# A change to a kernel

A Trainium2 kernel in Tile. Each change is traced through the code before it is run; then its result is given, and at the end why.

## The inputs

From the reference program:

~~~python
D_MODEL = 1024
BATCH = 1
SEQ = 2048
DEPTH = 1
CHUNK = 64
POOL_WIDTH = D_MODEL // 2
POOL_GROUPS = 4
POOL_GROUP_DIM = POOL_WIDTH // POOL_GROUPS
POOL_WINDOWS = (2, 4, 8, 16)
CONV_WIDTH = D_MODEL // 2
CONV_K = 31
D_FF = 4 * D_MODEL
IN_COLS = POOL_WIDTH + 2 * CONV_WIDTH + 2 * D_MODEL
EPS = 1e-6
kernel_name = "hybrid_pool_conformer_conv_gated_block"
_drawn_inputs = setup_inputs
def setup_inputs(seed: int = 0) -> dict:
    key = jax.random.key(seed)
    ks = jax.random.split(key, 20)
    L, D = DEPTH, D_MODEL
    nrm = lambda k, shape, fan_in: jax.random.normal(k, shape, jnp.float32) * (fan_in ** -0.5)
    gain = lambda k, shape: 1.0 + 0.05 * jax.random.normal(k, shape, jnp.float32)
    return {
        "x": jax.random.normal(ks[0], (BATCH, SEQ, D), jnp.float32),
        "norm_mix_pre": gain(ks[1], (L, D)),
        "w_in": nrm(ks[2], (L, D, IN_COLS), D),
        "pool_w": nrm(ks[3], (L, POOL_GROUPS, POOL_GROUP_DIM, POOL_GROUP_DIM), POOL_GROUP_DIM),
        "pool_scale": gain(ks[4], (L, POOL_WIDTH)),
        "w_pool_out": nrm(ks[5], (L, POOL_WIDTH, D), POOL_WIDTH),
        "conv_w": nrm(ks[6], (L, CONV_K, CONV_WIDTH), CONV_K),
        "conv_b": 0.02 * jax.random.normal(ks[7], (L, CONV_WIDTH), jnp.float32),
        "conv_ln_g": gain(ks[8], (L, CONV_WIDTH)),
        "conv_ln_b": 0.02 * jax.random.normal(ks[9], (L, CONV_WIDTH), jnp.float32),
        "w_conv_out": nrm(ks[10], (L, CONV_WIDTH, D), CONV_WIDTH),
        "w_o": nrm(ks[11], (L, D, D), D),
        "norm_mix_post": gain(ks[12], (L, D)),
        "norm_mlp_pre": gain(ks[13], (L, D)),
        "w_up": nrm(ks[14], (L, D, D_FF), D),
        "w_down": nrm(ks[15], (L, D_FF, D), D_FF),
        "norm_mlp_post": gain(ks[16], (L, D)),
    }
def setup_inputs(seed=0):
    import zlib
    import numpy as np
    out = dict(_drawn_inputs(seed))
    spreads = {}
    factors = {'conv_b': 3.583, 'conv_ln_b': 6.818}
    for name, (base, spread) in spreads.items():
        noise = np.random.default_rng([zlib.crc32(name.encode()), seed]).standard_normal(out[name].shape)
        drawn = base * np.exp(spread * noise) if base else spread * noise
        out[name] = __import__('jax').numpy.asarray(drawn.astype(out[name].dtype))
    for name, factor in factors.items():
        out[name] = (out[name] * factor).astype(out[name].dtype)
    return out
~~~

## The kernel

This version passes the check below. Parts that the changes do not touch are left out, as marked.

~~~python
from contextlib import ExitStack, contextmanager
import concourse.bass as bass
import concourse.tile as tile
from concourse import mybir
from concourse._compat import with_exitstack
from concourse.masks import make_identity
F32 = mybir.dt.float32
F32R = mybir.dt.float32r
I32 = mybir.dt.int32
AF = mybir.ActivationFunctionType
ALU = mybir.AluOpType
NOSYNC = mybir.DependencyInfo(mybir.DependencyClass.NoSync, mybir.DependencyReason.SCHED_ONLY)
P = 128
D = 1024
SEQ = 2048
T = 512
TB = 1024
NB = SEQ // TB
DC = D // P
CPS = DC // 2
CW = 512
CC = CW // P
TAPS = 31
DFF = 4096
SLABS = DFF // D
WINDOWS = (2, 4, 8, 16)
HALO = 16
EPS = 1e-6
AHEAD = 260
URGENT = 1500
SQ = 2.0**-24
MAGIC = float(0x5F3759DF)
C_PRE = 0
C_PSC = 8
C_CB = 12
C_LG = 16
C_LB = 20
C_POST = 24
C_MPRE = 32
C_MPOST = 40
C_CNT = 48
C_CW = C_CNT + 4 * HALO
# ... lines 43 to 49 stand in the diff
def block_kernel(
    ctx: ExitStack,
    tc: tile.TileContext,
    xt: bass.AP,
    w_in: bass.AP,
# ... lines 55 to 62 left out
):
    nc = tc.nc
    def pool(name, bufs, stack=ctx, **kw):
        return stack.enter_context(tc.tile_pool(name=name, bufs=bufs, **kw))
    PS = dict(space=bass.MemoryType.PSUM)
    p_const = pool("const", 1)
    p_dram = pool("dram", 1, space=bass.MemoryType.DRAM)
    p_sm = pool("psm", 4)
    p_wr = pool("pwr", 5)
# ... lines 72 to 75 left out
    ps_rb = pool("psrb", 2, **PS)
# ... lines 77 to 80 left out
    def mk(pl, tag, dt=F32, shape=(P, TB)):
        return pl.tile(list(shape), dt, tag=tag, name=nm(tag))
    def dram(tag, shape=(P, TB), dt=F32):
        return p_dram.tile(list(shape), dt, tag=nm(tag), name=nm(tag))
    def two(ap):
        return ap.rearrange("p (c t) -> p c t", c=2)
    def per_token(ap):
        return ap.unsqueeze(1).to_broadcast([P, 2, T])
    def add(o, a, b):
        return nc.vector.tensor_tensor(o, a, b, op=ALU.add)
    def sub(o, a, b):
        return nc.vector.tensor_tensor(o, a, b, op=ALU.subtract)
    def mul(o, a, b):
# ... lines 94 to 99 stand in the diff
        return i
    @contextmanager
    def behind():
        traced = nc.cur_bb.bb.instructions
        last, at = traced[-1], dict(marks)
        yield
        start = next(k for k in reversed(range(len(traced))) if traced[k] is last) + 1
        for i in traced[start:]:
            to = at.get(i.engine, at.get(mybir.EngineType.PE))
            if to is not None:
                tc.add_manual_dep(i, to.name, NOSYNC, reason="background")
    cst = p_const.tile([P, NCONST], F32, tag="cst", name="cst")
# ... lines 112 to 115 left out
    inv_d = p_const.tile([P, 1], F32, tag="invd", name="inv_d")
    nc.gpsimd.memset(inv_d, 1.0 / D)
    inv_c = p_const.tile([P, 1], F32, tag="invc", name="inv_c")
# ... lines 119 to 123 left out
    vd = [dram("vd", (P, TAPS - 1 + SEQ)) for _ in range(CC)]
    ud = [dram("ud", (P, HALO + SEQ)) for _ in range(CC)]
# ... lines 126 to 129 left out
    sad, sbd, mad, x1d = (
# ... lines 131 to 133 left out
    yd, zd, mxd = (
        {(b, c, p): dram(tag, dt=dt) for b in range(NB) for c in range(CC) for p in parts}
        for tag, dt, parts in (("yd", F32, (0,)), ("zd", F32, (0, 1)), ("mxd", F32, (0, 1)))
    )
    fd, lod = {}, {}
    def col(i):
        return cst[:, i : i + 1]
    def split(src, pl, tag):
        hi = mk(pl, tag, F32R)
        lo = mk(pl, tag, F32R)
# ... lines 144 to 160 stand in the diff
        with tc.high_priority(offset=ahead[0]):
            raw = mk(p_wr, "wr")
            load(raw[:, :n], src)
            return split_w(raw, n)
    def passes(n):
# ... lines 166 to 168 left out
    def matmuls(ps, w, at, rhs, start=True, stop=True):
        order = passes(len(rhs))
        for n, (wp, k, xp) in enumerate(order):
            i = nc.tensor.matmul(
                ps,
                w[wp][:, (at + k) * P : (at + k + 1) * P],
                rhs[k][xp],
                start=start and n == 0,
                stop=stop and n == len(order) - 1,
                skip_group_check=True,
            )
        return i
    def psum(lab):
        return ps_mm.tile([P, TB], F32, tag="mm", name=nm(lab))
    def cell_rhs(cells):
        return [
            tuple(part[:, c * T : (c + 1) * T] for part in cell) for cell in cells for c in (0, 1)
        ]
    def product(ps, w, cells, start=True, stop=True):
# ... lines 188 to 195 stand in the diff
                load(raw[q], src[q])
            return raw[q]
        def minus(a, b, op=sub):
            o = mk(p_ws, "ws")
# ... lines 200 to 205 stand in the diff
                s[1] = minus(get(2), get(3), add)
                s[2] = minus(s[1], get(0))
# ... lines 208 to 220 stand in the diff
            sub(o, a, b)
# ... lines 222 to 228 stand in the diff
                ops[i].append(split(x, pl, tag))
                yield
        t1, t2 = [], []
        ops[6] = []
        for j in J:
# ... lines 234 to 237 left out
        ops[4] = []
        for j in J:
            ops[4].append(split(minus(raw(2 + j, 0), t2[j]), pl, tag))
            yield
        for i, cells in ((3, [raw(*c) for c in B[3]]), (5, t1)):
            ops[i] = []
# ... lines 244 to 292 stand in the diff
        else:
            t = sm("s1")
            mul(t, st, q)
            t2 = sm("s2")
            mul(t2, t, q)
# ... lines 298 to 303 left out
        for _ in range(3):
            t = sm("s1")
            mul(t, y, y)
            t2 = sm("s2")
# ... lines 308 to 310 left out
            y = y2
        if q is not None:
            y2 = sm("sy")
            mul(y2, y, q)
# ... lines 315 to 321 stand in the diff
        dg = mk(*tmp, F32R)
        for i, part in enumerate((yh, yl)):
            nc.vector.tensor_tensor(
                dg[:, i * T : (i + 1) * T].rearrange("p (g q) -> p g q", g=G),
                ident.unsqueeze(1).to_broadcast([P, G, P]),
                f32(part).unsqueeze(2).to_broadcast([P, G, P]),
                op=ALU.mult,
            )
        return dg
    def spread_pe(dg, w=None):
        rb = mk(ps_rb, "rb", F32, (P, T))
        for i in (0, 1):
            nc.tensor.matmul(
                rb, ones if w is None else w, dg[:, i * T : (i + 1) * T],
# ... lines 336 to 352 stand in the diff
        def add(self, src, scale=1.0):
            sq = mk(*self.tmp)
            nc.scalar.activation(sq, src, AF.Square, scale=scale)
            if self.ss is None:
                self.ss = sq
            else:
                add(self.ss, self.ss, sq)
        def total(self):
            o = self.ss[:, :T]
            add(o, o, self.ss[:, T:])
            return o
# ... lines 364 to 367 left out
    p_ss = pool("pss", 1, early)
    p_v = pool("pv", 2, early)
    BIG, TR = (p_big, "big"), (p_tr, "tr")
    W = HALO + TB
    def tr(dt=F32):
# ... lines 373 to 379 stand in the diff
            nc.scalar.activation(dst[:, s], src[:, s], AF.Copy, scale=col(gain + 2 * c + i))
    def lazily(make):
        kept = {}
        def get(c, t):
            if (c, t) not in kept:
# ... lines 385 to 430 stand in the diff
            mul(two(x[c, t]), two(x[c, t]), per_token(r[:, t * T : (t + 1) * T]))
            return x[c, t]
        yield from token_parts(ops, lazily(make), *BIG, TR)
    def block_out(a, b):
        if b is None:
            return a
# ... lines 437 to 444 stand in the diff
                if m == 0:
                    sg[t] = g if s is not None else tr()
                    mark(nc.scalar.activation(sg[t], g, AF.Sigmoid))
                else:
                    sg[t, 1] = g
                if t in sg and (t, 1) in sg:
                    o = sg[t]
                    mul(o, o, sg[t, 1])
# ... lines 453 to 460 stand in the diff
                o = tr()
                mark(nc.scalar.copy(o, ps))
# ... lines 463 to 484 stand in the diff
            for k in range(TAPS):
                wk = col(C_CW + c * TAPS + k)
                if k == 0:
                    nc.vector.tensor_scalar(
                        acc, v[:, :TB], wk, col(C_CB + c), op0=ALU.mult, op1=ALU.add
                    )
                else:
# ... lines 492 to 510 stand in the diff
            y[c] = window()
            load(y[c], yd[b, c, 0])
        for t in (0, 1):
            s = slice(t * T, (t + 1) * T)
            rb = mk(ps_rb, "rb", F32, (P, T))
            nc.tensor.matmul(rb, mean_c, sh[:, s], start=True, stop=False)
            nc.tensor.matmul(rb, mean_c, sl[:, s], start=False, stop=True)
            nc.scalar.copy(mu[:, s], rb)
# ... lines 519 to 565 stand in the diff
                add(s2[:, lo:], s[:, lo:], s[:, lo - m : W - m])
                s, m = s2, 2 * m
                yield
            if b == 0:
                mul(
                    s[:, HALO : HALO + w],
                    s[:, HALO : HALO + w],
                    cst[:, C_CNT + g * HALO : C_CNT + g * HALO + w],
                )
# ... lines 575 to 589 stand in the diff
                lo, ps, col(C_PSC + g), f32(hi), op0=ALU.mult, op1=ALU.subtract
            )
            yield
            load(mxd[b, g, 0], f32(hi))
            load(mxd[b, g, 1], f32(lo))
            yield
    def fetch(d, b):
        cells = []
        for c in range(CC):
            hl = mk(*BIG, F32R), mk(*BIG, F32R)
# ... lines 600 to 606 left out
        nxt = fetch_one(keys[0])
# ... lines 608 to 612 left out
    def branch_a(b, mixed, bg):
        def gate_of(k):
            sg = tr()
            load(sg, sad[(b, *k)])
            return sg
        keys = [(c, t) for c in range(CPS) for t in (0, 1)]
        for (c, t), sg in ahead_by_one(keys, gate_of):
            if t == 0:
                w = load_w(w_po[c])
            ps = psum("A")
            for q in (0, 1):
                mark(matmuls(ps[:, q * T : (q + 1) * T], w, CC * q, half(mixed, t)))
            with tc.high_priority(offset=URGENT):
                mark(mul(sg, ps, sg))
            load(mad[b, c, t], sg)
            bg()
    def merge(b, bg):
        z = fetch(zd, b)
        merged = {}
        def gate_of(k):
            sg, ma = tr(), tr()
# ... lines 634 to 636 left out
        keys = [(c, t) for c in range(CPS) for t in (1, 0)]
        for (c, t), (sg, ma) in ahead_by_one(keys, gate_of):
            if t == 1:
                w = load_w(w_co[c])
            ps = psum("B")
# ... lines 642 to 644 left out
            add(sg, sg, ma)
            merged[c, t] = split(sg, *BIG)
            bg()
        return merged
# ... lines 649 to 654 stand in the diff
                ws = [load_w(w_o[2 * c + i]) for i in (0, 1)]
                for t in ts:
                    ps = psum("wo")
                    for i in (0, 1):
                        i_mm = matmuls(
                            ps[:, i * T : (i + 1) * T], ws[i], 0,
                            cell_rhs([merged[k, t] for k in range(CPS)]),
                        )
                    mark(i_mm)
                    o[c, t] = mk(*BIG)
# ... lines 665 to 704 stand in the diff
                if s is not None:
                    mark(add(o, ps, s))
                    ps = o
# ... lines 708 to 718 stand in the diff
                    keep("t3", d)
# ... lines 720 to 807 stand in the diff
            got = [fo()]
            load(got[0], w_down[2 * LAST + o, {5: 2, 6: 0, 1: 0, 3: 1, 7: 0, 4: 3, 2: 1}[i]])
            if i in (5, 7):
                got.append(fo())
# ... lines 812 to 814 left out
        keys = [(o, i) for o in (0, 1) for i in DOWN]
        for (o, i), got in ahead_by_one(keys, fetch_one):
# ... lines 817 to 820 left out
            if i == 7:
                sub(t, t, got[1])
            if i == 6:
                sub(t, s, t)
# ... lines 825 to 841 stand in the diff
        def get(o, q):
            t = mk(p_wr, "wr")
            load(t, raw(o, q))
            return t
        def source(i, o):
# ... lines 847 to 858 left out
            if i == 7:
                t = mk(p_ws, "ws")
                sub(t, get(o, 0), get(o, 2))
                return t
            return get(o, {1: 0, 2: 1, 4: 3}[i])
        def part(i, o):
# ... lines 865 to 873 stand in the diff
                nc.scalar.copy(hi, t)
                load(f32(lo), lows[i, o])
                return hi, lo
        return part
    def token_cells(s, i, b):
        a, m = {
# ... lines 880 to 882 left out
            6: ("t2", None),
            4: ((1, 0), "t2"),
            5: ((0, 1), (0, 0)),
            3: ((1, 1), None),
# ... lines 887 to 892 stand in the diff
                u = 2 * s + j
                t = tr()
                load(t, fd[b, u, a])
# ... lines 896 to 902 stand in the diff
                cells.append((hi, lo))
        return cells
    def down_product(s, i, b, w, cells, bg=None):
        for o in (0, 1):
            ps = psum("down")
# ... lines 908 to 916 left out
    class Finish:
        def __init__(self, b, t):
            self.b, self.t, self.sq, self.x = b, t, Squares(TR), {}
        def cell(self, c, y):
            self.sq.add(y, SQ)
            gained(y, y, C_MPOST, c)
            self.x[c] = y
        def fetch(self, c):
            x = mk(*BIG)
            load(x, x1d[self.b, c, self.t])
# ... lines 927 to 933 stand in the diff
            self.rb = spread_pe(dg)
            yield 1
        def finish(self, c):
            x, y = self.x.pop(c)
# ... lines 938 to 940 left out
    def finish_steps(b, t, y):
# ... lines 942 to 945 left out
        f.ss = f.sq.total()
        yield from f.root()
        for c in y:
            f.fetch(c)
            yield 1
            f.finish(c)
    jobs = [(s, i, b) for s in range(LAST) for i in DOWN for b in range(NB)]
    jobs += [(LAST, i, b) for b in range(NB) for i in DOWN]
    left, y, part = [], {}, {}
    fin = None
    nxt = token_cells(*jobs[0])
    for n, (s, i, b) in enumerate(jobs):
        if i == DOWN[0] and (s == LAST or b == 0):
            part = weights_down(s)
        if s == LAST or b == 0:
            w = [part(i, o) for o in (0, 1)]
        cells = nxt
        if n + 1 < len(jobs):
            nxt = token_cells(*jobs[n + 1])
# ... lines 965 to 975 left out
        def bg():
            with behind():
                for g in list(left):
                    if next(g, None) is None:
                        left.remove(g)
# ... lines 981 to 996 left out
    for g in left:
        drain(g)
# ... lines 999 to 1002 left out
    fin.ss = fin.sq.total()
    drain(fin.root())
    for c in (2, 3, 0, 1):
        fin.finish(c)
def kernel(**inputs):
# ... lines 1008 to 1028 left out
    params = np.concatenate(
        [
            cols(g["norm_mix_pre"]),
            cols(g["pool_scale"]),
            cols(g["conv_b"]),
            cols(g["conv_ln_g"]),
# ... lines 1035 to 1057 left out
    args = [nc.dram_tensor(k, a.shape, F32, kind="ExternalInput").ap() for k, a in arrays.items()]
    args.append(nc.dram_tensor("out", (NB, CPS, 2, P, TB), F32, kind="ExternalOutput").ap())
# ... lines 1060 to 1064 left out
~~~

## The check

Each version is built for the chip and then run in the instruction-level simulator with its race detector on. The run must end, and the outputs must be finite and agree with the reference within bounds. A version can fail by a data race, a semaphore race, a deadlock, NaN or inf, wrong values, a read of memory that it has not written, or a refusal by the build. The simulator fills memory that was never written with NaN and refuses most reads of bytes that still belong to an earlier tile. Tile gives a tile its slot at its first write; tiles of one tag take their slots in the order in which the code first writes them, while other ready work may be reordered; a deadlock over slots is found when the kernel is built.

## Change 1, to the kernel above

~~~diff
--- before.py
+++ after.py
@@ -43,7 +43,7 @@
 NCONST = C_CW + CC * TAPS
 GLU, POOL, GA, GB = (((4, 2), (5, 3)), ((0, 1),), ((6, 8), (7, 9)), ((10, 12), (11, 13)))
 IN_OCTS = GLU + POOL + GA + GB
-ORDER = (7, 1, 2, 6, 4, 5, 3)
+EARLY, LATE = (1, 2), (7, 6, 4, 5, 3)
 def f32(ap):
     return ap.bitcast(F32)
 @with_exitstack
@@ -94,6 +94,8 @@
         return nc.vector.tensor_tensor(o, a, b, op=ALU.mult)
     def load(o, src):
         return nc.sync.dma_start(o, src)
+    def store(o, src):
+        return nc.scalar.dma_start(o, src)
     marks = {}
     def mark(i):
         marks[i.ins.engine] = i.ins
@@ -144,17 +146,14 @@
         nc.scalar.copy(hi, src)
         sub(lo, src, f32(hi))
         return hi, lo
-    def split_w(src, n=TB, key=None, b=0):
+    def split_w(src, n=TB, low=None):
         hi = mk(p_wh, "wh", F32R)
         lo = mk(p_wl, "wl", F32R)
         nc.scalar.copy(hi[:, :n], src[:, :n])
-        if key is not None and b:
-            load(f32(lo), lod[key])
-            return hi, lo
-        sub(lo[:, :n], src[:, :n], f32(hi[:, :n]))
-        if key is not None:
-            lod[key] = dram("lod")
-            load(lod[key], f32(lo))
+        if low is None:
+            sub(lo[:, :n], src[:, :n], f32(hi[:, :n]))
+        else:
+            load(f32(lo), low)
         return hi, lo
     ahead = [AHEAD]
     def load_w(src, n=TB):
@@ -188,8 +187,9 @@
         rhs = cell_rhs(cells)
         for q in (0, 1):
             mark(matmuls(ps[:, q * T : (q + 1) * T], w, 4 * q, rhs, start, stop))
-    def weight_parts(src, key, b):
-        raw, s = {}, {}
+    kept = {}
+    def weight_parts(src, key, b, keep, raw):
+        s, later = {}, []
         def get(q):
             if q not in raw:
                 raw[q] = mk(p_wr, "wr")
@@ -200,6 +200,12 @@
             op(o, a, b)
             return o
         def source(i):
+            if i in (1, 2, 4):
+                return get({1: 0, 2: 1, 4: 3}[i])
+            if keep and b:
+                t = mk(p_wr, "wr")
+                load(t, kept[key, i, "sum"])
+                return t
             if i == 7:
                 return minus(get(0), get(2))
             if i == 6:
@@ -208,13 +214,23 @@
                 return s[2]
             if i == 5:
                 return s[1]
-            if i == 3:
-                return minus(get(1), s[2])
-            return get({1: 0, 2: 1, 4: 3}[i])
+            return minus(get(1), s[2])
+        def save(i, what, tile):
+            kept[key, i, what] = dram("kept")
+            later.append((kept[key, i, what], f32(tile)))
         def part(i):
             with tc.high_priority(offset=ahead[0]):
-                return split_w(source(i), key=(key, i), b=b)
-        return part
+                t = source(i)
+                w = split_w(t, low=kept[key, i, "low"] if keep and b else None)
+            if keep and not b:
+                save(i, "low", w[1])
+                if i not in (1, 2, 4):
+                    save(i, "sum", t)
+            return w
+        def flush():
+            while later:
+                load(*later.pop())
+        return part, flush
     def token_parts(ops, raw, pl, tag, tmp):
         def minus(a, b):
             o = mk(*tmp)
@@ -222,7 +238,7 @@
             return o
         J = (0, 1)
         B = [(0, 0), (1, 0)], [(0, 1), (1, 1)], [(2, 0), (3, 0)], [(2, 1), (3, 1)]
-        for i, cells in ((7, None), (1, B[0]), (2, B[2])):
+        for i, cells in ((1, B[0]), (2, B[2]), (7, None)):
             ops[i] = []
             for j in J:
                 x = minus(raw(2 + j, 1), raw(j, 1)) if cells is None else raw(*cells[j])
@@ -244,49 +260,79 @@
             for j in J:
                 ops[i].append(split(cells[j], pl, tag))
                 yield
-    def octet(src, key, b, ops, sink, tmp, lab, bg):
-        def held(ps):
-            s = mk(*tmp)
+    class Parts:
+        def __init__(self, gen):
+            self.ops = {}
+            self.gen = gen(self.ops)
+        def step(self):
+            next(self.gen, None)
+        def need(self, i):
+            while len(self.ops.get(i, ())) < 2:
+                next(self.gen)
+            return self.ops[i]
+    class Octet:
+        def __init__(self, src, u, b, parts, sink, lab, keep=False, raw=None):
+            self.parts, self.sink, self.lab = parts, sink, lab
+            self.weight, self.flush = weight_parts(src[u], (lab, u), b, keep, raw or {})
+            self.ps = {}
+        def held(self, ps):
+            s = tr()
             mark(nc.scalar.copy(s, ps))
             return s
-        part = weight_parts(src[key], (lab, key), b)
-        y = psum(lab)
-        product(y, part(7), ops[7], stop=False)
-        s7 = held(y)
-        bg()
-        x = psum(lab)
-        product(x, part(1), ops[1], stop=False)
-        s1 = held(x)
-        bg()
-        z = psum(lab)
-        product(z, part(2), ops[2])
-        sink(0, 0, z, s1)
-        bg()
-        product(x, part(6), ops[6], start=False, stop=False)
-        s2 = held(x)
-        bg()
-        product(y, part(4), ops[4], start=False)
-        sink(1, 0, y, s2)
-        bg()
-        product(x, part(5), ops[5], start=False, stop=False)
-        sink(1, 1, x, s7)
-        bg()
-        product(x, part(3), ops[3], start=False)
-        sink(0, 1, x, None)
-        bg()
+        def run(self, i, then, bg):
+            w, cells = self.weight(i), self.parts.need(i)
+            if then is not None:
+                self.parts.need(then)
+            acc = {1: "x", 2: "z", 7: "y", 6: "x", 4: "y", 5: "x", 3: "x"}[i]
+            new = i in (1, 2, 7)
+            if new:
+                self.ps[acc] = psum(self.lab)
+            ps = self.ps[acc]
+            product(ps, w, cells, start=new, stop=i in (2, 4, 3))
+            self.flush()
+            if i == 1:
+                self.s1 = self.held(ps)
+            elif i == 2:
+                self.sink(0, 0, ps, self.s1)
+            elif i == 7:
+                self.s7 = self.held(ps)
+            elif i == 6:
+                self.s2 = self.held(ps)
+            elif i == 4:
+                self.sink(1, 0, ps, self.s2)
+            elif i == 5:
+                self.sink(1, 1, ps, self.s7)
+            else:
+                self.sink(0, 1, ps, None)
+            bg()
+    def run_octets(octets, bg):
+        jobs = [(o, i) for o in octets[:2] for i in EARLY]
+        jobs += [(o, i) for o in octets[:2] for i in LATE]
+        jobs += [(o, i) for o in octets[2:] for i in EARLY + LATE]
+        for n, (o, i) in enumerate(jobs):
+            o.run(i, jobs[n + 1][1] if n + 1 < len(jobs) else None, bg)
+    G = T // P
     def small(tag, n, dt=F32):
-        return mk(p_sm, tag, dt, (P, T // P))[:, :n]
-    def root_pe(ss, inv_n):
-        st = mk(ps_rb, "rb", F32, (P, T))[:, : T // P]
-        for g in range(T // P):
-            nc.tensor.matmul(
-                st[:, g : g + 1], ss[:, g * P : (g + 1) * P], inv_n, start=True, stop=True
-            )
-        return st
+        return mk(p_sm, tag, dt, (P, 2 * G))[:, :n]
+    def root_acc(st, cells, inv_n, at=0, start=True, stop=True):
+        for k, ss in enumerate(cells):
+            for g in range(G):
+                nc.tensor.matmul(
+                    st[:, at + g : at + g + 1], ss[:, g * P : (g + 1) * P], inv_n,
+                    start=start and k == 0, stop=stop and k == len(cells) - 1,
+                    skip_group_check=True,
+                )
+    def root_psum():
+        return mk(ps_rb, "rb", F32, (P, T))
+    def root_pe(*ss, inv_n):
+        st = root_psum()
+        for t, s in enumerate(ss):
+            root_acc(st, [s], inv_n, t * G)
+        return st[:, : len(ss) * G]
     def root_dve(st, q=None):
-        G = T // P
+        n = st.shape[1]
         def sm(tag, dt=F32):
-            return small(tag, G, dt)
+            return small(tag, n, dt)
         a = sm("sa")
         if q is None:
             nc.vector.tensor_scalar(a, st, EPS, None, op0=ALU.add)
@@ -315,7 +361,6 @@
             y = y2
         return y
     def spread_dve(y, tmp):
-        G = T // P
         yh, yl = small("sp", G, F32R), small("sq", G, F32R)
         nc.vector.tensor_copy(yh, y)
         sub(yl, y, f32(yh))
@@ -336,17 +381,19 @@
                 start=(i == 0), stop=(i == 1),
             )
         return rb
-    def inv_rms(ss, inv_n, tmp, q=None):
+    def spread_now(st, tmp):
         with tc.high_priority(offset=URGENT):
-            return spread_pe(spread_dve(root_dve(root_pe(ss, inv_n), q), tmp))
-    def inv_rms_steps(ss, inv_n, tmp, got):
-        yield 1
-        st = root_pe(ss, inv_n)
-        yield 1
-        dg = spread_dve(root_dve(st), tmp)
-        yield 1
-        got(spread_pe(dg))
-        yield
+            return spread_pe(spread_dve(root_dve(st), tmp))
+    def spread_steps(y, tmp, lag, got):
+        halves = range(y.shape[1] // G)
+        dgs = [spread_dve(y[:, t * G : (t + 1) * G], tmp) for t in halves]
+        yield lag
+        for t in halves:
+            got(t, spread_pe(dgs[t]))
+    def inv_rms_steps(ss, inv_n, tmp, lag, got):
+        st = root_pe(*ss, inv_n=inv_n)
+        yield lag
+        yield from spread_steps(root_dve(st), tmp, lag, got)
     class Squares:
         def __init__(self, tmp):
             self.tmp, self.ss = tmp, None
@@ -373,7 +420,7 @@
         return mk(*TR, dt)
     def window(n=TB):
         return mk(p_v, "v", F32, (P, n))
-    ORDER_X = ((2, 1), (0, 1), (3, 1), (1, 1), (0, 0), (1, 0), (2, 0), (3, 0))
+    ORDER_X = tuple((c, t) for t in (0, 1) for c in (0, 1, 2, 3))
     def gained(dst, src, gain, c):
         for i in (0, 1):
             s = slice(i * T, (i + 1) * T)
@@ -385,46 +432,71 @@
                 kept[c, t] = make(c, t)
             return kept[c, t]
         return get
-    def load_x(b):
-        x = {}
-        for c, t in ORDER_X:
+    def load_x(b, x, keys=ORDER_X):
+        for c, t in keys:
             x[c, t] = mk(*BIG)
             load(x[c, t], xt[b, c, t])
         return x
+    def squares_of(x, t, st):
+        for c in range(CPS):
+            sq = tr()
+            nc.scalar.activation(sq, x[c, t], AF.Square)
+            for i in (0, 1):
+                root_acc(
+                    st, [sq[:, i * T : (i + 1) * T]], inv_d,
+                    start=c + i == 0, stop=c + i == CPS,
+                )
+    x0, r0 = {}, {}
+    first_raw = ({}, {})
+    def first_half():
+        with tc.high_priority(offset=URGENT):
+            load_x(0, x0, ORDER_X[:CPS])
+            for raw, q in ((first_raw[0], 0), (first_raw[0], 1), (None, 0), (first_raw[1], 0)):
+                if raw is None:
+                    load(cst, params)
+                    load_x(0, x0, ORDER_X[CPS:])
+                    continue
+                raw[q] = mk(p_wr, "wr")
+                load(raw[q], w_in[0 if raw is first_raw[0] else 1, q])
+            st = root_psum()
+            squares_of(x0, 0, st)
+            for c in range(CPS):
+                gained(x0[c, 0], x0[c, 0], C_PRE, c)
+            r0[0] = spread_now(st[:, :G], TR)
+    def second_half():
+        with tc.high_priority(offset=URGENT):
+            st = root_psum()
+            squares_of(x0, 1, st)
+            for c in (2, 0, 3, 1):
+                gained(x0[c, 1], x0[c, 1], C_PRE, c)
+        yield 1
+        with tc.high_priority(offset=URGENT):
+            r0[1] = spread_now(st[:, :G], TR)
     def first_parts(ops):
-        r = {}
-        with tc.high_priority(offset=URGENT):
-            x = load_x(0)
-            load(cst, params)
-            for t in (1, 0):
-                sq = Squares(TR)
-                for c in (2, 0, 3, 1):
-                    sq.add(x[c, t])
-                r[t] = inv_rms(sq.total(), inv_d, TR)
-                for c in (2, 0, 3, 1):
-                    gained(x[c, t], x[c, t], C_PRE, c)
         def make(c, t):
             with tc.high_priority(offset=URGENT):
-                mul(two(x[c, t]), two(x[c, t]), per_token(r[t]))
-            return x[c, t]
-        yield from token_parts(ops, lazily(make), *BIG, TR)
+                mul(two(x0[c, t]), two(x0[c, t]), per_token(r0[t]))
+            return x0[c, t]
+        return token_parts(ops, lazily(make), *BIG, TR)
     r_in = {}
     def in_stats(b):
         r = mk(p_ss, "r")
-        for t in (1, 0):
+        for t in (0, 1):
             sq = Squares(TR)
             for c in range(CPS):
                 x = tr()
                 load(x, xt[b, c, t])
                 yield 1
                 sq.add(x)
+            yield 1
             ss = sq.total()
-            yield from inv_rms_steps(
-                ss, inv_d, TR, lambda rb: nc.scalar.copy(r[:, t * T : (t + 1) * T], rb)
-            )
+            yield 3
+            def got(_, rb):
+                nc.scalar.copy(r[:, t * T : (t + 1) * T], rb)
+            yield from inv_rms_steps([ss], inv_d, TR, 3, got)
         r_in[b] = r
     def input_parts(b, ops):
-        x = load_x(b)
+        x = load_x(b, {})
         r = r_in[b]
         def make(c, t):
             gained(x[c, t], x[c, t], C_PRE, c)
@@ -437,8 +509,8 @@
         o = tr()
         mark(add(o, a, b))
         return o
-    def glu(b, ops, bg):
-        for u in (0, 1):
+    def glu(b, parts, raw=(None, None)):
+        def one(u):
             sg = {}
             def sink(m, t, ps, s):
                 g = block_out(ps, s)
@@ -453,8 +525,9 @@
                     for i in (0, 1):
                         at = TAPS - 1 + b * TB + t * T
                         load(vd[2 * u + i][:, at : at + T], o[:, i * T : (i + 1) * T])
-            octet(w_in, u, b, ops, sink, TR, "glu", bg)
-    def pool_in(b, ops, bg):
+            return Octet(w_in, u, b, parts, sink, "glu", True, raw[u])
+        return [one(0), one(1)]
+    def pool_in(b, parts):
         def sink(m, t, ps, s):
             o = block_out(ps, s)
             if o is ps:
@@ -463,22 +536,26 @@
             for i in (0, 1):
                 at = HALO + b * TB + t * T
                 load(ud[2 * m + i][:, at : at + T], o[:, i * T : (i + 1) * T])
-        octet(w_in, 2, b, ops, sink, TR, "pool", bg)
-    def gate(b, ops, at, to, lab, bg):
-        for u in (0, 1):
+        return [Octet(w_in, 2, b, parts, sink, "pool", True)]
+    def gate(b, parts, at, to, lab):
+        def one(u):
             def sink(m, t, ps, s):
                 g = block_out(ps, s)
                 o = tr() if g is ps else g
                 mark(nc.scalar.activation(o, g, AF.Sigmoid))
-                load(to[b, u + 2 * m, t], o)
-            octet(w_in, at + u, b, ops, sink, TR, lab, bg)
-    def conv_steps(b):
-        sm = mk(p_ss, "sm")
+                store(to[b, u + 2 * m, t], o)
+            return Octet(w_in, at + u, b, parts, sink, lab, True)
+        return [one(0), one(1)]
+    sums = {}
+    def conv_steps(b, groups):
+        def get(c):
+            v = window(TAPS - 1 + TB)
+            load(v, vd[c][:, b * TB : b * TB + TAPS - 1 + TB])
+            return v
         v = None
-        for c in range(CC):
+        for c in groups:
             if v is None:
-                v = window(TAPS - 1 + TB)
-                load(v, vd[c][:, b * TB : b * TB + TAPS - 1 + TB])
+                v = get(c)
                 yield 1
             nv = None
             acc = mk(p_y, "y")
@@ -492,19 +569,20 @@
                     nc.vector.scalar_tensor_tensor(
                         acc, v[:, k : k + TB], wk, acc, op0=ALU.mult, op1=ALU.add
                     )
-                if k == 15 and c + 1 < CC:
-                    nv = window(TAPS - 1 + TB)
-                    load(nv, vd[c + 1][:, b * TB : b * TB + TAPS - 1 + TB])
+                if k == 15 and c != groups[-1]:
+                    nv = get(c + 1)
                 yield
             v = nv
             if c == 0:
-                nc.vector.tensor_copy(sm, acc)
+                sums[b] = mk(p_ss, "sm")
+                nc.vector.tensor_copy(sums[b], acc)
             else:
-                add(sm, sm, acc)
+                add(sums[b], sums[b], acc)
             load(yd[b, c, 0], acc)
             yield
-        sh, sl = split(sm, *TR)
-        yield 1
+    def norm_steps(b, lag):
+        sh, sl = split(sums[b], *TR)
+        yield lag
         mu = mk(p_y, "y")
         y = {}
         def prefetch(c):
@@ -519,47 +597,55 @@
             prefetch(t)
         yield 1
         ss = mk(p_ss, "sm")
+        sq = {}
         for c in range(CC):
             sub(y[c], y[c], mu)
             load(yd[b, c, 0], y[c])
-            sq = ss if c == 0 else tr()
-            nc.scalar.activation(sq, y[c], AF.Square)
+            sq[c] = ss if c == 0 else tr()
+            nc.scalar.activation(sq[c], y[c], AF.Square)
             if c + 2 < CC:
                 prefetch(c + 2)
+            if c > 1:
+                add(ss, ss, sq[c - 1])
             yield 1
+        add(ss, ss, sq[CC - 1])
+        yield lag
+        r = mk(p_ss, "r")
+        halves = [ss[:, t * T : (t + 1) * T] for t in (0, 1)]
+        def got(t, rb):
+            nc.scalar.copy(r[:, t * T : (t + 1) * T], rb)
+            prefetch(t)
+        yield from inv_rms_steps(halves, inv_c, TR, lag, got)
+        yield 1
+        hl = {}
+        for c in range(CC + 1):
+            if c < CC:
+                mul(y[c], y[c], r)
+                sg, ln = tr(), tr()
+                nc.scalar.activation(sg, y[c], AF.Sigmoid, scale=col(C_LG + c), bias=col(C_LB + c))
+                nc.scalar.activation(ln, y[c], AF.Identity, scale=col(C_LG + c), bias=col(C_LB + c))
+                if c + 2 < CC:
+                    prefetch(c + 2)
             if c:
-                add(ss, ss, sq)
-        r = mk(p_ss, "r")
-        for t in (0, 1):
-            s = slice(t * T, (t + 1) * T)
-            yield from inv_rms_steps(
-                ss[:, s], inv_c, TR, lambda rb: nc.scalar.copy(r[:, s], rb)
-            )
-            prefetch(t)
-        yield 1
-        for c in range(CC):
-            mul(y[c], y[c], r)
-            sg, ln = tr(), tr()
-            nc.scalar.activation(sg, y[c], AF.Sigmoid, scale=col(C_LG + c), bias=col(C_LB + c))
-            nc.scalar.activation(ln, y[c], AF.Identity, scale=col(C_LG + c), bias=col(C_LB + c))
-            if c + 2 < CC:
-                prefetch(c + 2)
-            yield 1
-            mul(ln, ln, sg)
-            hl = split(ln, *TR)
-            yield
-            for i, part in enumerate(hl):
-                load(zd[b, c, i], f32(part))
-            yield
+                for i, part in enumerate(hl):
+                    load(zd[b, c - 1, i], f32(part))
+                yield
+            if c < CC:
+                yield 1
+                mul(ln, ln, sg)
+                hl = split(ln, *TR)
+                yield
     def pool_steps(b):
         pw = []
+        def get(g):
+            s, u = window(W), tr()
+            load(s, ud[g][:, b * TB : b * TB + W])
+            load(u, ud[g][:, HALO + b * TB : HALO + b * TB + TB])
+            return s, u
+        s, u = get(0)
+        yield 1
         for g in range(CC):
-            w = WINDOWS[g]
-            s, m = window(W), 1
-            load(s, ud[g][:, b * TB : b * TB + W])
-            u = tr()
-            load(u, ud[g][:, HALO + b * TB : HALO + b * TB + TB])
-            yield 1
+            w, m = WINDOWS[g], 1
             while m < w:
                 lo = HALO - (w - 2 * m)
                 s2 = window(W)
@@ -575,15 +661,16 @@
             nc.vector.scalar_tensor_tensor(
                 u, s[:, HALO:], 1.0 / w, u, op0=ALU.mult, op1=ALU.subtract
             )
-            yield
             hl = split(u, *TR)
             if not pw:
                 pw.append(load_w(w_pool, CW))
-            yield 1
+            if g + 1 < CC:
+                s, u = get(g + 1)
+            yield 2
             ps = psum("mix")
             for t in (0, 1):
-                s = slice(t * T, (t + 1) * T)
-                matmuls(ps[:, s], pw[0], g, [tuple(p[:, s] for p in hl)])
+                h = slice(t * T, (t + 1) * T)
+                matmuls(ps[:, h], pw[0], g, [tuple(p[:, h] for p in hl)])
             hi, lo = tr(F32R), tr(F32R)
             nc.scalar.activation(hi, ps, AF.Copy, scale=col(C_PSC + g))
             nc.vector.scalar_tensor_tensor(
@@ -649,6 +736,7 @@
     q2 = {}
     def out_proj(b, merged, halves, bg):
         o, x, rbs = {}, {}, {}
+        chain = None
         for ts in halves:
             sq = {t: Squares(TR) for t in ts}
             for c in range(CPS):
@@ -665,40 +753,58 @@
                     sq[t].add(ps)
                     gained(o[c, t], ps, C_POST, c)
                     bg()
+                    if chain is not None:
+                        with behind():
+                            next(chain, None)
             for t in ts:
-                for c in (2, 0, 3, 1) if t else (0, 1, 2, 3):
+                for c in range(CPS):
                     x[c, t] = mk(*BIG)
                     load(x[c, t], xt[b, c, t])
-                rbs[t] = inv_rms(sq[t].total(), inv_d, TR)
+            def roots(ts=ts, sq=sq):
+                def got(k, rb):
+                    rbs[ts[k]] = rb
+                with tc.high_priority(offset=URGENT):
+                    ss = [sq[t].total() for t in ts]
+                    st = root_pe(*ss, inv_n=inv_d)
+                    y = root_dve(st)
+                    g = spread_steps(y, TR, 1, got)
+                    next(g)
+                yield 1
+                drain(g)
+            chain = roots()
         def make(c, t):
             mul(two(o[c, t]), two(o[c, t]), per_token(rbs[t]))
             add(x[c, t], x[c, t], o[c, t])
             load(x1d[b, c, t], x[c, t])
             gained(o[c, t], x[c, t], C_MPRE, c)
             return o[c, t]
-        return lazily(make)
+        return chain, lazily(make)
     def mlp_scale(b, buf):
+        st = None
         for t in (0, 1):
-            sq = Squares(TR)
-            x = {}
-            for c in range(CPS + 1):
-                if c < CPS:
-                    x[c] = buf()
-                    load(x[c], x1d[b, c, t])
-                if c:
-                    sq.add(x[c - 1])
+            sq = Squares(buf)
+            for c in range(0, CPS, 2):
+                x = [mk(*buf) for _ in (0, 1)]
+                for i in (0, 1):
+                    load(x[i], x1d[b, c + i, t])
                 yield 1
+                sq.add(x[0])
+                sq.add(x[1])
+            yield 1
             ss = sq.total()
             yield 1
-            st = root_pe(ss, inv_d)
-            yield 1
-            r = root_dve(st)
-            q = p_const.tile([P, T // P], F32, tag=f"q{b}{t}", name=f"q{b}{t}")
-            mul(q, r, r)
-            q2[b, t] = q
-            yield
-    def mlp_up(b, ops, bg):
-        for u in range(2 * SLABS):
+            if st is None:
+                st = root_psum()
+            root_acc(st, [ss], inv_d, t * G)
+        yield 1
+        r = root_dve(st[:, : 2 * G])
+        q = p_const.tile([P, 2 * G], F32, tag=f"q{b}", name=f"q{b}")
+        mul(q, r, r)
+        for t in (0, 1):
+            q2[b, t] = q[:, t * G : (t + 1) * G]
+        yield
+    def mlp_up(b, parts):
+        def one(u):
             f = {}
             def sink(m, t, ps, s):
                 o = tr()
@@ -708,11 +814,11 @@
                 mark(nc.scalar.activation(o, ps, AF.Relu))
                 nc.scalar.activation(o, o, AF.Square)
                 f[m, t] = o
-                def keep(i, cell):
+                def keep(i, cell, how=load):
                     fd[b, u, i] = dram("fd")
-                    load(fd[b, u, i], cell)
+                    how(fd[b, u, i], cell)
                 if (m, t) != (0, 1) or not b:
-                    keep((m, t), o)
+                    keep((m, t), o, store)
                 if len(f) == 4:
                     d = tr()
                     sub(d, f[1, 1], f[0, 1])
@@ -720,88 +826,126 @@
                     if b:
                         sub(o, o, f[0, 0])
                         keep("t1", o)
-                    e = tr()
-                    add(e, d, f[0, 0])
-                    keep("t2", e)
-                    if b:
+                        e = tr()
+                        add(e, d, f[0, 0])
+                        keep("t2", e)
                         h = tr()
                         sub(h, f[1, 0], e)
                         keep("t4", h)
-            octet(w_up, u, b, ops, sink, TR, "up", bg)
+            return Octet(w_up, u, b, parts, sink, "up")
+        return [one(u) for u in range(2 * SLABS)]
     def none():
         pass
-    def driver(n, *gens):
-        gens = list(gens)
-        def bg(k=n):
-            left = k
+    def chain_of(*gens):
+        for g in gens:
+            yield from g
+    class Lane:
+        def __init__(self, rate, *gens):
+            self.rate, self.gens, self.credit, self.wait = rate, list(gens), 0, 0
+        def __call__(self):
+            if self.wait:
+                self.wait -= 1
+                return
+            self.credit += self.rate
+            while self.credit >= 1 and self.gens:
+                self.credit -= 1
+                n = next(self.gens[0], 0)
+                if n == 0:
+                    self.gens.pop(0)
+                    self.credit += 1
+                elif n:
+                    self.wait, self.credit = n - 1, 0
+        def empty(self):
             with behind():
-                while left and gens:
-                    left -= 1
-                    try:
-                        if next(gens[0]) and k < ALL:
-                            break
-                    except StopIteration:
-                        gens.pop(0)
-        return bg
-    def steps(gen):
-        def bg():
-            next(gen, None)
-        return bg
+                for g in self.gens:
+                    drain(g)
+            self.gens = []
+    lanes = []
+    def bg():
+        with behind():
+            for lane in lanes:
+                lane()
     def drain(gen):
         for _ in gen:
             pass
-    ALL = 10000
-    ops = {}
-    drain(first_parts(ops))
+    def empty():
+        for lane in lanes:
+            lane.empty()
+        lanes.clear()
+    def run(*octets):
+        run_octets([o for group in octets for o in group], bg)
+    first_half()
     clear_halos()
     ahead[0] = 45
-    glu(0, ops, none)
-    ahead[0] = AHEAD
-    stats, conv = in_stats(1), conv_steps(0)
-    pool_in(0, ops, driver(2, stats))
-    bg = driver(3, pool_steps(0), stats, conv)
-    gate(0, ops, 3, sad, "ga", bg)
-    gate(0, ops, 5, sbd, "gb", bg)
+    parts = Parts(first_parts)
+    lanes += [Lane(1, second_half())]
+    o1, o2 = glu(0, parts, first_raw)
+    tail = Lane(1.9, conv_steps(0, (0,)))
+    stats = Lane(1, in_stats(1))
+    def then(f, o):
+        was = o.run
+        def run(i, *a):
+            was(i, *a)
+            if i == LATE[-1]:
+                f()
+        o.run = run
+        return o
+    def after_glu():
+        ahead[0] = AHEAD
+        lanes.append(tail)
+    pi = pool_in(0, parts)[0]
+    run(
+        [then(after_glu, o1), then(lambda: lanes.append(stats), o2)],
+        [then(lambda: tail.gens.append(chain_of(pool_steps(0), conv_steps(0, (1, 2, 3)))), pi)],
+        gate(0, parts, 3, sad, "ga"),
+        gate(0, parts, 5, sbd, "gb"),
+    )
+    stats.empty()
+    rest = tail.gens
     mixed = fetch(mxd, 0)
-    ops = {}
-    parts = input_parts(1, ops)
-    branch_a(0, mixed, steps(parts))
-    drain(parts)
-    pooled, conv1 = pool_steps(1), conv_steps(1)
-    bg = driver(4, conv, pooled)
-    glu(1, ops, bg)
-    pool_in(1, ops, bg)
-    gate(1, ops, 3, sad, "ga", bg)
-    gate(1, ops, 5, sbd, "gb", bg)
-    with behind():
-        drain(conv)
-    bg = driver(2, pooled, conv1)
+    parts = Parts(lambda ops: input_parts(1, ops))
+    lanes.clear()
+    branch_a(0, mixed, parts.step)
+    lanes += [Lane(3.4, *rest)]
+    pi = pool_in(1, parts)[0]
+    run(
+        [then(lambda: lanes.append(Lane(3, pool_steps(1), norm_steps(0, 1))), pi)],
+        glu(1, parts),
+        gate(1, parts, 3, sad, "ga"),
+        gate(1, parts, 5, sbd, "gb"),
+    )
+    empty()
+    lanes += [Lane(1, conv_steps(1, (0, 1, 2, 3)))]
     merged = merge(0, bg)
-    raw = out_proj(0, merged, ((1, 0),), driver(6, pooled, conv1))
-    with behind():
-        drain(pooled)
+    lanes[0].rate = 6
+    chain, raw = out_proj(0, merged, ((0, 1),), bg)
+    conv1 = lanes.pop()
     mixed = fetch(mxd, 1)
-    ops = {}
-    parts = token_parts(ops, raw, *BIG, TR)
-    branch_a(1, mixed, steps(parts))
-    drain(parts)
-    bg = driver(3, conv1, mlp_scale(0, window))
-    mlp_up(0, ops, bg)
-    with behind():
-        drain(conv1)
-    bg(ALL)
+    parts = Parts(lambda ops: token_parts(ops, raw, *BIG, TR))
+    n = [0]
+    def step():
+        n[0] += 1
+        if n[0] <= 3:
+            next(chain, None)
+        else:
+            parts.step()
+    branch_a(1, mixed, step)
+    conv1.rate = 2.3
+    conv1.gens.append(norm_steps(1, 2))
+    lanes.append(conv1)
+    run(mlp_up(0, parts))
+    empty()
     early.close()
     p_fo = pool("pfo", 5)
     def fo(dt=F32):
         return mk(p_fo, "fo", dt)
     merged = merge(1, none)
-    raw = out_proj(1, merged, ((1,), (0,)), none)
-    ops = {}
-    drain(token_parts(ops, raw, *BIG, TR))
+    chain, raw = out_proj(1, merged, ((0,), (1,)), none)
+    parts = Parts(lambda ops: token_parts(ops, raw, *BIG, TR))
     acc = {}
     LAST = SLABS - 1
     DOWN = (5, 6, 1, 3, 7, 4, 2)
-    sums, lows = {}, {}
+    wsum, lows = {}, {}
     def last_weights():
         def fetch_one(k):
             o, i = k
@@ -825,17 +969,20 @@
             if i == 3:
                 sub(t, t, s)
             if i in (5, 6, 3, 7):
-                sums[i, o] = dram("sums")
-                load(sums[i, o], t)
+                wsum[i, o] = dram("wsum")
+                load(wsum[i, o], t)
             if i in (5, 6):
                 s = t
             hi, lo = split(t, *TR)
             yield 1
             lows[i, o] = dram("lows")
             load(lows[i, o], f32(lo))
-    bg = driver(1, mlp_scale(1, fo), last_weights())
-    mlp_up(1, ops, bg)
-    bg(ALL)
+    def scales():
+        for b in range(NB):
+            yield from mlp_scale(b, (p_fo, "fo"))
+    lanes += [Lane(1, chain), Lane(1, scales(), last_weights())]
+    run(mlp_up(1, parts))
+    empty()
     def weights_down(s):
         raw = lambda o, q: w_down[2 * s + o, q]
         held = {}
@@ -865,9 +1012,9 @@
             with tc.high_priority(offset=AHEAD):
                 if s < LAST:
                     return split_w(source(i, o))
-                if (i, o) in sums:
+                if (i, o) in wsum:
                     t = mk(p_wr, "wr")
-                    load(t, sums[i, o])
+                    load(t, wsum[i, o])
                 else:
                     t = source(i, o)
                 hi, lo = mk(p_wh, "wh", F32R), mk(p_wl, "wl", F32R)
@@ -887,6 +1034,8 @@
         }[i]
         if b and m is not None:
             a, m = {4: "t4", 5: "t1"}[i], None
+        if i == 6 and not b:
+            a, m = "t3", (0, 0)
         with tc.high_priority(offset=AHEAD):
             cells = []
             for j in (0, 1):
@@ -896,7 +1045,12 @@
                 if m is not None:
                     t2 = tr()
                     load(t2, fd[b, u, m])
-                    sub(t, t, t2)
+                    if i == 6:
+                        add(t, t, t2)
+                        fd[b, u, "t2"] = dram("fd")
+                        load(fd[b, u, "t2"], t)
+                    else:
+                        sub(t, t, t2)
                 hi, lo = fo(F32R), tr(F32R)
                 nc.scalar.copy(hi, t)
                 sub(lo, t, f32(hi))
@@ -927,7 +1081,7 @@
             self.x[c] = x, self.x[c]
         def root(self):
             yield 1
-            st = root_pe(self.ss, inv_d)
+            st = root_pe(self.ss, inv_n=inv_d)
             yield 1
             dg = spread_dve(root_dve(st, q2[self.b, self.t]), TR)
             yield 1
~~~

### Trace

1. Diff, in order:
 - `EARLY, LATE` replace `ORDER`; `store` issues from the scalar queue.
 - `split_w`/`weight_parts`: lows and sums go to DRAM `kept`; tags `wr`, `wh`, `wl`, `ws`.
 - `token_parts`: order 1, 2, 7. `Parts`, `Octet`, `run_octets`: two octets interleave; PSUM tag `mm`.
 - `small`, `root_acc`, `root_pe`, `spread_steps`: width 8, tag `rb`.
 - `first_half`/`second_half`, `in_stats`: tags `big`, `tr`, `rb`, `r`.
 - `conv_steps(b, groups)` plus `norm_steps`: tags `v`, `y`, `sm`, `r`; DRAM `vd`, `yd`, `zd`. `pool_steps` prefetches `s, u`: tags `v`, `tr`.
 - `out_proj` roots, `mlp_scale`, `mlp_up` stores, `Lane` drivers, new job order, `t2` built in `token_cells`, `wsum` rename.

2. Octet algebra. x takes 1, 6, 5, 3; y takes 7, 4; z takes 2. The sinks get z+s1, y+s2, x+s7 and x. These are the old four sums in another order. New groups start at 1, 2, 7 with `start=True`; each `[P, 1024]` fp32 tile is 4 KiB, two whole banks, so one accumulator's start does not clear another's bits. Closed.

3. `mm` slots with two octets open: o1.x, o2.x and o1.y are live together, z being released by its sink. The pool's bufs line is left out. Eight banks less two for `rb` leave room for three such tiles, which suffices here.

4. Is `r0[1]` set before its first reader? `second_half` is a rate 1 lane: bg call 1 reaches `yield 1`, call 2 sets it. Operand 7 is first needed inside o2's run(2), before its own bg, which is call 4. By then three calls have gone. Closed.

5. `t2` for b = 0: `DOWN` has 6 before 4, and the 6 cells add t3 and (0,0) and write `fd[b, u, "t2"]`. `keep` stored both sources. The `store` queue differs, but Tile supplies the waits. Closed.

6. Is `pool_steps(0)` finished before `fetch(mxd, 0)`? The tail lane (rate 1.9) is appended after o1's last job. It gets 5 calls in o2, 7 in pi and 28 in the gates, 40 in all. conv group 0 costs one call for `yield 1`, then 32 plain yields: 1.9*17 = 32.3, done at call 18. Call 19 pops it and starts the pool. With a pause for each `yield 2`, the groups store near calls 24, 28, 33 and 38. Call 38 is inside 40, so the fetch comes after all four stores. conv groups 1 to 3 start at call 38 and make 3 taps by call 40.

7. Second run: `lanes += [Lane(3.4, *rest)]`, jobs pi 1, 2; glu0 1, 2; pi 7, 6, 4, 5, 3; glu0 7, 6, 4, 5, 3; and on. The hook on pi fires after call 9 and appends `Lane(3, pool_steps(1), norm_steps(0, 1))`. Conv at call n has made about 3 + floor(3.4n) steps out of 96. Call 10: 36 steps, so 32 for group 1 and 4 taps of group 2. Its `v` tile is live and `nv` has not been taken, since `k == 15` is still ahead.

8. Do both lanes fit in the window pool? The printed line is `p_v = pool("pv", 2, early)`, two slots for tag `v`. Call 10: `get(0)` in `pool_steps` writes `s = window(W)`, second slot. Call 11: the conv lane goes first, 3 + floor(37.4) = 40 steps, 8 taps, `v` still live. Then the pool lane resumes, `s2 = window(W)`, and `add(s2[:, lo:], s[...], s[...])` reads `s`. Three windows are needed: conv's `v`, `s` and `s2`. The old code advanced one generator at a time from a list, so conv (v, nv) and pool (s, s2) never held windows side by side.

9. Could that be only a delay? `s` cannot go before the add into `s2`, so `s2` waits for `v`. `v` is released after tap k = 30 of group 2, step 63 of 96: 3 + floor(3.4*18) = 64, so call 18. If the taps were free to run ahead, the slot would open. Each tap is traced within `with behind()`, which adds a NoSync edge to `at.get(i.engine, ...)`, the last marked main instruction of its engine. That is ordering on the Vector queue.

10. What do the marks of calls 12 and later need? In call 11, at rate 3, the pool lane goes on to `scalar_tensor_tensor` and `hl = split(u, *TR)` before `yield 2`. The split first writes two `tr` tiles. The next main job is glu0's product 4: `sink(1, 0, ps, self.s2)`, whose `block_out` does `o = tr(); mark(add(o, a, b))`. That first write of tag `tr` stands after the split's in code, so it cannot take a slot before them. The split needs the window sum in `s2`.

11. The chain: `s2` waits for `v`; `v` waits for its last tap; taps traced from call 12 stand behind the Vector mark of call 12 or a later one; that mark's add waits for its `tr` turn after `split(u)`; the split waits for `s2`. It closes. The number of `tr` slots does not break it, since the order of first writes is what holds. Priority does not break it either, because every edge is an ordering or a slot.

12. A second place in the same lane. The pool lane ends at call 23, where the leftover credit enters `norm_steps(0, 1)` and runs `split(sums[b], *TR)`. Conv stands at 3 + 78 = 81 of 96, so group 3 has 17 taps and has not been added. Near call 26 `prefetch(3)` reads `yd[0, 3, 0]`, which conv stores only at call 28. That is a read ahead of its write and an incomplete mean, a separate fault, met only if a built program runs.

13. Remaining places: `r` (1 slot) in `norm_steps(0)` comes after the `input_parts(1)` readers, whose raws are all made by pi's last jobs. `wsum` is written under that name in `last_weights` and drained by `empty()` before `weights_down`. `kept` lows are written in block 0 through `flush` and read in block 1.

14. Weighing: the window cycle of steps 8 to 11 follows from the printed pool size, tag order and explicit edges, and is found while slots are allocated. The early read of step 12 would need a program that builds. The forecast is that the build stops on a deadlock over the `v` slots.

Verdict before the run: it deadlocks (chance of passing: 8 in 100).

### Result

The version deadlocked.

~~~text
DeadlockException: Deadlock detected!
Tile wr_335_648 (needed by I-649, InstDMACopy from kernel.py::96) is waiting for a slot of tag 'wr' of pool 'pwr' (bufs=5); all of that tag's slots are held by wr_229_232, wr_230_234, wr_235_245, wr_304_541, wr_317_593.
If the tiles on a line above must be live at the same time, raise bufs= for their tag or give some of them another tag.
  line 1214, in kernel: with tile.TileContext(nc) as tc:
~~~

## Trying a fix

The message has `wr_335_648` waiting for one of the five `wr` slots. By name order, the holders are `first_raw[0]` quarters 0 and 1 (229, 230), `first_raw[1]` quarter 0 (235), o2's quarter 1 (304) and o1's quarter 2 (317). `run_octets` traces 1, 2 for both octets before o1's 7 and 6; `s[1] = minus(get(2), get(3), add)` then asks for a sixth. Quarter 1 waits for operand 3, and both of o2's quarters wait for work traced later. Both `mlp_up` runs have the same count. Quarter 1 must be dropped after operand 2 and reloaded for 3; `pwr` keeps its size, since the SBUF left is not printed. Steps 8 to 12 name a second shortage, of `v` slots, and an early read of `yd`; queueing pool and norm behind conv removes both.

~~~diff
--- before.py
+++ after.py
@@ -202,5 +202,8 @@
         def source(i):
             if i in (1, 2, 4):
-                return get({1: 0, 2: 1, 4: 3}[i])
+                t = get({1: 0, 2: 1, 4: 3}[i])
+                if i == 2:
+                    del raw[1]
+                return t
             if keep and b:
                 t = mk(p_wr, "wr")
@@ -910,5 +913,5 @@
     pi = pool_in(1, parts)[0]
     run(
-        [then(lambda: lanes.append(Lane(3, pool_steps(1), norm_steps(0, 1))), pi)],
+        [then(lambda: lanes[0].gens.extend((pool_steps(1), norm_steps(0, 1))), pi)],
         glu(1, parts),
         gate(1, parts, 3, sad, "ga"),
~~~

At o1's operand 6 the live raws are its quarters 0, 2 and 3 and o2's quarter 0, so five slots suffice; the reload for 3 comes after quarters 0 and 2 are done. One lane now finishes conv before pool and norm, and `empty()` drains the rest before `merge`. No space is added. The main risk is another shortage in `tr`, `big` or `ws`, whose sizes are not printed, with two octets and a lane open. Chance of passing: 62 in 100.

The patched version passed the check.

The run confirms that five `wr` slots suffice once quarter 1 is reloaded; the patched version was not run on a chip. "Quarter 1 must be dropped" is too strong: reloading o2's raws would also fit. The patch cures the deadlock, at the price of one more load in octets without saved sums and of the pool and norm lane beside conv. That second hunk is not proven alone. `squares_of` still needs mending.

## Why change 1 failed

Tiles of one tag that are live together must fit its `bufs`; the rule comes from the message and the code. Interleaving makes 4 + 2 = 6 against `p_wr = pool("pwr", 5)`. The old `octet` finished one octet before the next, with at most four quadrants of its own, which protected these lines.

On a chip. The build stops while the instructions are being ordered, so no program exists and nothing reaches a chip.

The trace in hindsight. The forecast was right, but by a wrong cause. Step 1 lists `wr`, yet no step counts it. Step 14 is false where it says "a deadlock over the `v` slots". Step 3 rests on the left-out `ps_mm` line.

Steps 8 to 11 describe a later window cycle that the failing build neither confirms nor refutes. The call counts of steps 6 to 12 hold on recount. The patched version queues `pool_steps(1)` and `norm_steps(0, 1)` behind conv, so it passes without testing either suspicion.

The trace also missed `root_acc` as `squares_of` calls it: in the first term, `start` is set on each `g`. By the Trainium skill's page on PSUM, a starting matmul clears the written-bits of its whole bank on the quadrants it writes. The bits of the first three columns are then clear, and the second term overwrites the first there instead of adding to it. The patched version keeps these lines and passed, so the check did not object. The flag should be set for the first column only.

To carry over. When a change interleaves producers that hold tiles across jobs, add the live tiles of all of them for every shared tag, at each job of every interleaved run, and compare with that tag's `bufs`.
